# A change to a kernel

A Trainium2 kernel in Tile. Each change is traced through the code before it is run; then its result is given, and at the end why.

## The inputs

From the reference program:

~~~python
D_MODEL = 1024
BATCH = 1
SEQ = 256
DEPTH = 2
N_HEADS = 16
HEAD_DIM = D_MODEL // N_HEADS
N_KV_GROUPS = 4
HEADS_PER_GROUP = N_HEADS // N_KV_GROUPS
N_BRANCH = 3
CMP_LEN = 32
CMP_STRIDE = 16
CMP_HIDDEN = 4 * HEAD_DIM
SLC_LEN = 64
SLC_TOP_N = 16
WINDOW = 512
Q_BLOCK = 64
D_FF = 2816
CONV_WIDTH = 3
RMS_EPS = 1e-6
NEG_INF = -1e30
FORCE_SCORE = 1e30
GRID_W = 64
CTX_LEN = 256
N_MIXERS = 3
Q_BLOCK_2 = 128
ROPE_BASE = 10000.0
NORM_EPS = 1e-6
DIFF_DH = 64
DIFF_HEADS = D_MODEL // (2 * DIFF_DH)
GQA_DH = 128
GQA_HEADS = D_MODEL // GQA_DH
GQA_KV_HEADS = max(GQA_HEADS // 4, 1)
GQA_GROUP = GQA_HEADS // GQA_KV_HEADS
GLA_HEADS = 4
GLA_DK = D_MODEL // 2
GLA_DV = D_MODEL
GLA_DK_H = GLA_DK // GLA_HEADS
GLA_DV_H = GLA_DV // GLA_HEADS
GLA_GATE_RANK = 16
GLA_TAU = 16.0
GLA_CHUNK = 64
FFN_HIDDEN = ((8 * D_MODEL // 3 + 255) // 256) * 256
N_A = len(range(0, DEPTH, N_MIXERS))
N_B = len(range(1, DEPTH, N_MIXERS))
N_C = len(range(2, DEPTH, N_MIXERS))
def setup_inputs(seed=0):
    out = dict(first_inputs(seed))
    for name, value in second_inputs(seed + 1).items():
        if name != "x":
            out[name + "_2"] = value
    return out
def setup_inputs(seed=0):
    import zlib
    import numpy as np
    out = dict(_drawn_inputs(seed))
    spreads = {}
    factors = {'ada_b': 2.814,
     'kv_norm_g': 3.07,
     'kv_ada_b': 8.0,
     'cmp_pos': 3.199,
     'ada_b_2': 5.0,
     'norm1_g_2': 8.0,
     'norm2_g_2': 8.0,
     'diff_q_norm_2': 8.0,
     'diff_k_norm_2': 8.0,
     'diff_lambda_q1_2': 64.0,
     'diff_lambda_k1_2': 64.0,
     'diff_lambda_q2_2': 8.0,
     'diff_lambda_k2_2': 8.0,
     'diff_subln_2': 8.0,
     'gqa_q_norm_2': 8.0,
     'gqa_k_norm_2': 8.0}
    for name, (base, spread) in spreads.items():
        noise = np.random.default_rng([zlib.crc32(name.encode()), seed]).standard_normal(out[name].shape)
        drawn = base * np.exp(spread * noise) if base else spread * noise
        out[name] = jnp.asarray(drawn.astype(out[name].dtype))
    for name, factor in factors.items():
        out[name] = (out[name] * factor).astype(out[name].dtype)
    return out
~~~

## The kernel

This version passes the check below. Parts that the changes do not touch are left out, as marked.

~~~python
import math
from contextlib import ExitStack
import numpy as np
import concourse.bacc as bacc
import concourse.bass as bass
import concourse.tile as tile
from concourse import mybir
from concourse._compat import with_exitstack
from concourse.bass_utils import run_bass_kernel_spmd
from concourse.masks import make_identity
F32 = mybir.dt.float32
BF16 = mybir.dt.bfloat16
F32R = mybir.dt.float32r
AF = mybir.ActivationFunctionType
ALU = mybir.AluOpType
AX = mybir.AxisListType
PSUM = bass.MemoryType.PSUM
P = 128
D = 1024
KT = D // P
T = 256
TT = T // P
FF = 2816
NF = FF // P
EPS = 1e-6
LAMBDA_INIT = 0.8 - 0.6 * math.exp(0.0)
BIG = 1e30
NCMP = 15
COLS = {}
ROWS = {}
def _register(table, names):
    at = 0
    for name, width in names:
        table[name] = (at, width)
        at += width
    return at
NCOL = _register(COLS, [
    ("norm_g", 96), ("kv_norm", 8), ("norm1", 16), ("norm2", 16),
    ("conv", 24), ("ada_b", 144), ("kv_ada_b", 16), ("ada_b2", 96), ("subln", 1), ("pos", 32), ("valid", 2),
])
NROW = _register(ROWS, [
    ("dq", 64), ("dk", 64), ("gq", 128), ("gk", 128), ("lq1", 64), ("lk1", 64), ("lq2", 64), ("lk2", 64),
])
CFG = {"rate": 1.4, "early": 40, "bfill": (5.2, 0.1, 2.6), "kvfill": 5.0, "nsa_fill": 2.6, "diff_fill": 1.0, "diff_mid": 3.0, "rates": {},
       "ctx_at": 0, "order": "a002 a010 a011 b00 b01 a012 a020 a021 a022 k0 k1 a100 a101 a102 a110 a111 a112 "
                             "b02 b03 b04 b05 a120 a121 a122 b10 b11 b12 b13 b14 b15"}
class Slots:
    def __init__(self, src, width=None, n=None):
        if width is None:
            self.parts = src
        else:
            n = n or src.shape[1] // width
            self.parts = [src[:, k * width:(k + 1) * width] for k in range(n)]
        self.i = 0
    def next(self):
        self.i += 1
        return self.parts[(self.i - 1) % len(self.parts)]
class Kern:
    def __init__(self, tc, ctx, I, out, dbg):
        self.tc, self.nc, self.I, self.out, self.dbg = tc, tc.nc, I, out, dbg or {}
        pool = lambda name, bufs, **k: ctx.enter_context(tc.tile_pool(name=name, bufs=bufs, **k))
        self.cp = pool("consts", 1)
        self.rawp = pool("raw", 6)
        self.splitp = pool("split", 4)
        self.arena = pool("arena", 12)
# ... lines 66 to 83 left out
        self.nsa_fill = self.cfg["nsa_fill"]
        self.ahead = None
    def name(self, s):
        self.n += 1
        return f"{s}.{self.ph}.{self.n}"
    def ps(self, shape=(P, 512), tag="ps"):
        return self.psp.tile(list(shape), F32, tag=tag, bufs=6 if tag == "ps" else 2, name=self.name(tag))
    def chunk(self, dt=F32):
        return self.arena.tile([P, 2048], dt, tag="chunk", name=self.name("chunk"))
    def w(self, shape, tag, bufs=None, dt=F32):
        kw = {"bufs": bufs} if bufs else {}
        return self.wk.tile(list(shape), dt, tag=tag, name=self.name(tag), **kw)
    def col(self, name, i=0, n=None):
        at, width = COLS[name]
        n = width if n is None else n
        return self.cols[:, at + i:at + i + n]
    def row(self, name):
        at, width = ROWS[name]
        return self.rows[:, at:at + width]
    def setup(self):
        nc, I = self.nc, self.I
        self.cols = self.cp.tile([P, NCOL], F32, name="cols")
        self.x = self.cp.tile([P, TT, D], F32, name="x")
        self.xc = self.cp.tile([P, TT, D], F32, name="xc")
        nc.sync.dma_start(self.x, I["x"])
        self.srow(0)
        nc.sync.dma_start(self.cols, I["cols"])
        self.ident = self.cp.tile([P, P], F32, name="ident")
        make_identity(nc, self.ident)
        self.epsd = self.cp.tile([P, 1], F32, name="epsd")
        nc.vector.memset(self.epsd, D * EPS)
        self.nhalf = self.cp.tile([P, 16], F32, name="nhalf")
        nc.vector.memset(self.nhalf, -0.5)
    def tick(self, n=1):
        if self.started:
            self.credit += self.cfg["rates"].get(self.ph, self.cfg["rate"]) * n
        for _ in range(2):
            nxt = self.fetched[3] if self.fetched else self.queue[0][3] if self.queue else None
            if self.hold or nxt is None or self.credit < len(nxt):
                return
            self.credit -= len(nxt)
            self.step()
    def fetch(self):
        if not self.queue:
            return None
        src, j, key, conds, vs = self.queue.pop(0)
        return self.raw_half(src[j]), j, key, conds, vs
    def step(self):
        nc = self.nc
        raw, j, key, conds, vs = self.fetched or self.fetch()
        self.fetched = self.fetch()
        if not vs:
            vs.extend(self.cp.tile([P, KT], F32, name=self.name("vec")) for _ in conds)
        for (cond, bias), v in zip(conds, vs):
            junk = self.w([P, D], "vjunk", bufs=1, dt=BF16)
            nc.vector.scalar_tensor_tensor(junk, raw, 1.0, self.srow(cond), op0=ALU.mult, op1=ALU.mult,
                                           accum_out=v[:, j:j + 1])
        if j == KT - 1:
            for i, ((cond, bias), v) in enumerate(zip(conds, vs)):
                nc.vector.tensor_tensor(v, v, bias, op=ALU.add)
                self.vec[key, i] = v
            self.vec[key] = True
    def need(self, key):
        n = 0
        while key not in self.vec:
            assert self.fetched or self.queue, key
            self.step()
            n += 1
        if n:
            self.forced.append((self.ph, key, n))
        return self.vec[key]
    def peek(self):
        if self.ahead is None and self.filler is not None:
            self.advance()
        return self.ahead
    def advance(self):
        ph, self.ph = self.ph, "ctx"
        try:
            self.ahead = next(self.filler)
        except StopIteration:
            self.ahead = self.filler = None
        self.ph = ph
    def fd(self, us):
        while us > 0 and self.peek() is not None:
            us -= self.ahead[1]
            self.advance()
    def fa(self):
        if self.side is not None:
            try:
                next(self.side)
                return
            except StopIteration:
                self.side = None
        nxt = self.peek()
        if nxt is not None and (nxt[0] == "a" or nxt[0] == "p" and self.run_p):
            self.advance()
    def raw_half(self, src):
        t = self.rawp.tile([P, 1024], F32, tag="raw", name=self.name("raw"))
        wdt = 1
        for z in src.shape[1:]:
            wdt *= z
        dst = t[:, :wdt]
        if len(src.shape) == 3:
            dst = dst.rearrange("p (a b) -> p a b", a=src.shape[1])
        self.nc.sync.dma_start(dst, src)
        return t
    def raw_slab(self, src):
        return [self.raw_half(src[:, 0:1024]), self.raw_half(src[:, 1024:2048])]
    def split(self, src, width=1024):
        hi = self.splitp.tile([P, 1024], F32R, tag="whi", name=self.name("whi"))
        lo = self.splitp.tile([P, 1024], F32R, tag="wlo", name=self.name("wlo"))
        self.nc.scalar.copy(hi[:, :width], src)
        self.nc.vector.tensor_tensor(lo[:, :width], src, hi[:, :width].bitcast(F32), op=ALU.subtract)
        return hi, lo
    def slab(self, src):
        if not isinstance(src, tuple):
            src = (src[:, 0:1024], src[:, 1024:2048])
        with self.tc.high_priority(offset=self.early):
            out = [self.split(self.raw_half(z)) for z in src]
        self.tick()
        return out
    def gemv(self, src, key, conds):
        vs = []
        self.queue.extend((src, j, key, conds, vs) for j in range(KT))
    def first_ffn(self, g, win):
        nc, I = self.nc, self.I
        srow = self.srow(0)
        xn = self.chunk().rearrange("p (t d) -> p t d", t=TT)
        for t in range(TT):
            r = self.norm_r(self.x, t)
            nc.scalar.activation(xn[:, t], self.x[:, t], AF.Copy, scale=r)
        xT = self.chunk().rearrange("p (k t) -> p k t", k=KT)
        for q in range(4):
            ps = self.ps([P, 2, T])
            for k in range(2):
                for t in range(TT):
                    kt = 2 * q + k
                    nc.tensor.transpose(ps[:, k, t * P:(t + 1) * P], xn[:, t, kt * P:(kt + 1) * P], self.ident)
            nc.scalar.activation(xT[:, 2 * q:2 * q + 2], ps, AF.Copy, scale=math.sqrt(D))
        hi = self.chunk(F32R).rearrange("p (k t) -> p k t", k=KT)
        lo = self.chunk(F32R).rearrange("p (k t) -> p k t", k=KT)
        ab = self.cp.tile([P, KT, 2], F32, name=self.name("AB"))
        ws, pss = [], []
        def unit(s, k):
            ks = slice(k * P, (k + 1) * P)
            for half in range(2):
                whi, wlo = ws[s][half]
                out = pss[s][half]
                mm = nc.tensor.matmul
                mm(out, whi[:, ks], hi[:, k], start=(k == 0), stop=False)
                mm(out, whi[:, ks], lo[:, k], start=False, stop=False)
                mm(out, wlo[:, ks], hi[:, k], start=False, stop=(k == KT - 1))
        done = 0
        for item in "AAWAWAWAWAAA":
            if item == "W":
                s = len(ws)
                whi, wlo = self.chunk(F32R), self.chunk(F32R)
                for half in range(2):
                    c = slice(half * 1024, (half + 1) * 1024)
                    raw = self.raw_half(win[s][:, c])
                    nc.scalar.copy(whi[:, c], raw)
                    nc.vector.tensor_tensor(wlo[:, c], raw, whi[:, c].bitcast(F32), op=ALU.subtract)
                ws.append([(whi[:, h * 1024:(h + 1) * 1024], wlo[:, h * 1024:(h + 1) * 1024]) for h in range(2)])
                pss.append([self.ps([P, T], "ps" if s < 3 else "fps") for _ in range(2)])
                for k in range(done):
                    unit(s, k)
                continue
            k = done
            a, b = ab[:, k, 1:2], ab[:, k, 0:1]
            for v in range(2):
                raw = self.raw_half(I["ada_w"][v][k])
                junk = self.w([P, D], "vjunk", bufs=1, dt=BF16)
                nc.vector.scalar_tensor_tensor(junk, raw, 1.0, srow, op0=ALU.mult, op1=ALU.mult,
                                               accum_out=ab[:, k, v:v + 1])
            bb, ba = (self.col("ada_b", v * 8 + k, 1) for v in range(2))
            nc.vector.tensor_tensor(b, b, bb, op=ALU.add)
            nc.vector.tensor_scalar(a, a, ba, 1.0, op0=ALU.add, op1=ALU.add)
            nc.vector.tensor_tensor(a, a, g[:, k:k + 1], op=ALU.mult)
            tmp = self.w([P, T], "htmp", bufs=2)
            nc.vector.tensor_scalar(tmp, xT[:, k], a, b, op0=ALU.mult, op1=ALU.add)
            nc.scalar.copy(hi[:, k], tmp)
            nc.vector.tensor_tensor(lo[:, k], tmp, hi[:, k].bitcast(F32), op=ALU.subtract)
            done += 1
            for s in range(len(ws)):
                unit(s, k)
        hid = self.hid4()
        for s in range(4):
            self.swiglu(*pss[s], hid[s])
        self.hT = (hi, lo)
        return self.hT, hid
    def swiglu(self, gate, up, dst):
        nc = self.nc
        sg = self.w([P, T], "sg", bufs=2)
        nc.scalar.activation(sg, gate, AF.Silu)
        nc.vector.tensor_tensor(sg, sg, up, op=ALU.mult)
        self.put(dst, sg)
    def srow(self, cond):
        if cond not in self.srows:
            t = self.cp.tile([P, D], F32, name=f"srow{cond}")
            self.nc.sync.dma_start(t, self.I["crow"][cond:cond + 1, :].to_broadcast([P, D]))
            self.nc.scalar.activation(t, t, AF.Silu)
            self.srows[cond] = t
        return self.srows[cond]
    def ab(self, key_shift, key_scale, g, i=0):
        self.need(key_shift)
        self.need(key_scale)
        a = self.cp.tile([P, KT], F32, name=self.name("A"))
        self.nc.vector.scalar_tensor_tensor(a, self.vec[key_scale, i], 1.0, g, op0=ALU.add, op1=ALU.mult)
        return a, self.vec[key_shift, i]
    def grow(self, key, g=None, weight=1.0, i=0, tag="ps"):
        nc = self.nc
        self.need(key)
        v = self.vec[key, i]
        if g is not None:
            gc = self.w([P, KT], "gcol")
            nc.vector.scalar_tensor_tensor(gc, v, weight, g, op0=ALU.mult, op1=ALU.mult)
            v = gc
        ps = self.ps([KT, P], tag)
        nc.tensor.transpose(ps, v, self.ident)
        vt = self.w([P, P], "diag", bufs=4)[:KT]
        nc.scalar.copy(vt, ps)
        row = self.dram.tile([KT, P], F32, name=self.name("row"))
        nc.scalar.dma_start(row, vt)
        G = self.w([P, D], "G", bufs=2)
# ... lines 308 to 310 left out
    def rstd(self, ss, n, scale, eps_col=None, out=None):
        nc = self.nc
        v = self.w([P, n], "rv", bufs=4)
        if eps_col is None:
            nc.vector.tensor_scalar(v, ss, scale, EPS, op0=ALU.mult, op1=ALU.add)
        else:
            nc.vector.scalar_tensor_tensor(v, ss, scale, eps_col, op0=ALU.mult, op1=ALU.add)
        r = out if out is not None else self.w([P, n], "rr", bufs=4)
        nc.gpsimd.tensor_tensor(r, v, self.nhalf[:, 0:n], op=ALU.pow)
        return r
    def stats(self, x, t):
        nc = self.nc
        junk = self.w([P, 512], "junk", bufs=1, dt=BF16)
        ss = self.w([P, 2], "ss", bufs=4)
        for c in range(2):
            nc.scalar.activation(junk, x[:, t, c * 512:(c + 1) * 512], AF.Square, accum_out=ss[:, c:c + 1])
        return ss
    def rsum(self, ss):
        g = self.nc.gpsimd
        r = self.w([P, 1], "rr", bufs=4)
        v = self.w([P, 1], "rv", bufs=4)
        g.tensor_tensor(v, ss[:, 0:1], self.epsd, op=ALU.add)
        g.tensor_tensor(v, v, ss[:, 1:2], op=ALU.add)
        g.tensor_tensor(r, v, self.nhalf[:, 0:1], op=ALU.pow)
        return r
    def norm_r(self, x, t):
        return self.rsum(self.stats(x, t))
    def boundary(self, x, ab, post=None, f1=0.0, f2=0.0, f3=0.0):
        diags = []
        for t in range(TT):
            if post is not None:
                post(t)
            diags.append(self.norm_r(x, t))
        self.hold = True
        self.fd(f1)
        gen = self.norm_T(x, diags, ab, "ps")
        next(gen)
        self.fd(f2)
        for _ in gen:
# ... lines 350 to 352 left out
        return self.hT
    def norm_T(self, x, diags, ab, tag, step_kt=False):
        nc = self.nc
        hi = self.chunk(F32R).rearrange("p (k t) -> p k t", k=KT)
        lo = self.chunk(F32R).rearrange("p (k t) -> p k t", k=KT)
        step = 4 if tag == "ps" else 1
        rb = None
        for base in range(0, 4, step):
            pss = [self.ps(tag=tag) for _ in range(step)]
            ks = range(2 * base, 2 * (base + step))
            for t in range(TT):
                for kt in ks:
                    p = pss[kt // 2 - base]
                    o = (kt % 2) * T + t * P
                    nc.tensor.transpose(p[:, o:o + P], x[:, t, kt * P:(kt + 1) * P], self.ident)
            if rb is None:
                yield
                rp = self.ps([P, T], tag)
                for t in range(TT):
                    nc.tensor.matmul(rp[:, t * P:(t + 1) * P], diags[t].to_broadcast([P, P]), self.ident,
                                     start=True, stop=True)
                rb = self.w([P, T], "rb", bufs=1)
                nc.scalar.activation(rb, rp, AF.Copy, scale=math.sqrt(D))
                if callable(ab):
                    ab = ab()
                a, b = ab
            for kt in ks:
                if step_kt:
                    yield
                src = pss[kt // 2 - base][:, (kt % 2) * T:(kt % 2 + 1) * T]
                tmp = self.w([P, T], "htmp", bufs=2)
                nc.vector.scalar_tensor_tensor(tmp, src, a[:, kt:kt + 1], rb, op0=ALU.mult, op1=ALU.mult)
                nc.scalar.activation(hi[:, kt, :], tmp, AF.Identity, bias=b[:, kt:kt + 1])
                nc.vector.scalar_tensor_tensor(lo[:, kt, :], tmp, b[:, kt:kt + 1], hi[:, kt, :].bitcast(F32),
                                               op0=ALU.add, op1=ALU.subtract)
            if base + step < 4:
                yield
        self.hT = (hi, lo)
    def hid8(self):
        hi = self.chunk(F32R).rearrange("p (k t) -> p k t", k=8)
        lo = self.chunk(F32R).rearrange("p (k t) -> p k t", k=8)
        return [(hi[:, k, :], lo[:, k, :]) for k in range(8)]
    def hid4(self):
        c = self.chunk(F32R).rearrange("p (k t) -> p k t", k=8)
        return [(c[:, k, :], c[:, 4 + k, :]) for k in range(4)]
    def put(self, dst, src, scale=None):
        nc = self.nc
        hi, lo = dst
        if scale is None:
            nc.scalar.copy(hi, src)
            nc.vector.tensor_tensor(lo, src, hi.bitcast(F32), op=ALU.subtract)
        else:
            nc.scalar.activation(hi, src, AF.Copy, scale=scale)
            nc.vector.scalar_tensor_tensor(lo, src, scale, hi.bitcast(F32), op0=ALU.mult, op1=ALU.subtract)
    def mm3(self, out, shi, slo, mhi, mlo, first, last):
        mm = self.nc.tensor.matmul
        mm(out, shi, mhi, start=first, stop=False)
        mm(out, shi, mlo, start=False, stop=False)
        mm(out, slo, mhi, start=False, stop=last)
    def b_tile(self, ps, h, w):
        hhi, hlo = h
        whi, wlo = w
        for kt in range(KT):
            self.mm3(ps, whi[:, kt * P:(kt + 1) * P], wlo[:, kt * P:(kt + 1) * P], hhi[:, kt, :], hlo[:, kt, :],
                     kt == 0, kt == KT - 1)
    def a_step(self, acc, kx, w, first, last, t):
        mm = self.nc.tensor.matmul
        khi, klo = kx
        whi, wlo = w
        sl = slice(t * P, (t + 1) * P)
        for c in range(len(acc)):
            cs = slice(c * 512, (c + 1) * 512)
            mm(acc[c], khi[:, sl], whi[:, cs], start=first, stop=False)
            mm(acc[c], khi[:, sl], wlo[:, cs], start=False, stop=False)
        for c in range(len(acc)):
            cs = slice(c * 512, (c + 1) * 512)
            mm(acc[c], klo[:, sl], whi[:, cs], start=False, stop=last)
    def a_block(self, tiles, src, tag="ps", label=None):
        acc = [self.ps(tag=tag) for _ in range(TT)]
        for s in range(2):
            for half in range(2):
# ... lines 434 to 437 left out
                for k in range(2 * half, 2 * half + 2):
                    kt = 4 * s + k
                    ww = tuple(z[:, (k % 2) * 512:(k % 2 + 1) * 512] for z in w[half])
                    for t in range(TT):
                        self.a_step([acc[t]], tiles[kt], ww, kt == 0, kt == KT - 1, t)
        self.acc2 = acc
    def block(self, tiles, src):
        for _ in self.a_block(tiles, src):
            pass
        return self.acc2
    def proj_gen(self, tiles, src, pre, mid=None):
        pre()
        accs = [None, None]
        for s in range(2):
            for b in range(2):
                if s == 0:
                    accs[b] = [self.ps() for _ in range(TT)]
                elif b == 1 and mid is not None:
                    mid(accs[0])
                w = self.slab(src[2 * b + s])
                for half in range(2):
                    for k in range(2 * half, 2 * half + 2):
                        kt = 4 * s + k
                        ww = tuple(z[:, (k % 2) * 512:(k % 2 + 1) * 512] for z in w[half])
                        for t in range(TT):
                            self.a_step([accs[b][t]], tiles[kt], ww, kt == 0, kt == KT - 1, t)
                    yield
        self.acc4 = [[accs[0][t], accs[1][t]] for t in range(TT)]
    def proj(self, gen):
        for _ in gen:
            pass
        return self.acc4
    def ffn_in(self, h, src, dst, tag="ps", label=None):
        nc = self.nc
        if label is not None:
            yield label
        g, u = self.slab(src)
        ps = self.ps(tag=tag)
        self.b_tile(ps[:, 0:T], h, g)
        yield label
        self.b_tile(ps[:, T:2 * T], h, u)
        self.swiglu(ps[:, 0:T], ps[:, T:2 * T], dst)
    def ffn(self, h, win, wout, before_last, hid=None):
        acc = None
        ready = hid is not None
        if hid is None:
            hid = self.hid4()
        for j in range(0, NF, 4):
            n = min(4, NF - j)
            if j + n == NF:
                before_last()
            for k in range(0 if j == 0 and ready else n):
                for _ in self.ffn_in(h, win[j + k], hid[k]):
                    self.fa()
                self.fa()
            if acc is None:
                acc = [[self.ps() for _ in range(2)] for _ in range(TT)]
            last = j + n == NF
            if last:
                w = self.slab(wout[j // 2])
                for t in range(TT):
                    for k in range(n):
                        self.a_step(acc[t], hid[k], w[k], False, k == n - 1, t)
            else:
                for k in range(n):
                    if k % 2 == 0:
                        w = self.slab(wout[(j + k) // 2])
                    for t in range(TT):
                        self.a_step(acc[t], hid[k], w[k % 2], j + k == 0, False, t)
                    self.fa()
        return acc
    def post1(self, x, acc, G, t):
        nc = self.nc
        ss = self.w([P, 2], "ss", bufs=4)
        junk = self.w([P, 512], "junk", bufs=1, dt=BF16)
        for c in range(2):
            nc.scalar.activation(junk, acc[t][c], AF.Square, accum_out=ss[:, c:c + 1])
            nc.vector.tensor_tensor(acc[t][c], acc[t][c], G[:, c * 512:(c + 1) * 512], op=ALU.mult)
        r = self.rsum(ss)
        for c in range(2):
            xs = x[:, t, c * 512:(c + 1) * 512]
            nc.vector.scalar_tensor_tensor(xs, acc[t][c], r, xs, op0=ALU.mult, op1=ALU.add)
    def post2(self, x, src, G, t, cs):
        nc = self.nc
        for z, c in zip(src, cs):
            nc.vector.tensor_tensor(z, z, G[:, c * 512:(c + 1) * 512], op=ALU.mult)
        for z, c in zip(src, cs):
            xs = x[:, t, c * 512:(c + 1) * 512]
            nc.vector.tensor_tensor(xs, xs, z, op=ALU.add)
    def conv_mixer(self, h, before_last):
        nc, I = self.nc, self.I
# ... lines 529 to 532 left out
        for s in range(12):
            for half in self.slab(I["a_w_in"][s]):
                parts.append(half)
                if len(parts) < 3:
                    continue
# ... lines 538 to 546 left out
                y, z = sl.next(), sl.next()
                nc.vector.tensor_scalar(y, v, self.col("conv", 16 + j, 1), None, op0=ALU.mult)
                nc.vector.scalar_tensor_tensor(y[:, 1:], v[:, :T - 1], self.col("conv", 8 + j, 1), y[:, 1:],
                                               op0=ALU.mult, op1=ALU.add)
                nc.vector.scalar_tensor_tensor(y[:, 2:], v[:, :T - 2], self.col("conv", j, 1), y[:, 2:],
                                               op0=ALU.mult, op1=ALU.add)
                nc.vector.tensor_tensor(z, y, pb[:, 0:T], op=ALU.mult)
                self.put(hid[j], z)
# ... lines 555 to 557 left out
    def kv_proj(self, h):
        nc, I = self.nc, self.I
# ... lines 560 to 567 left out
        cts = Slots(r1[:, 1024:2048], T)
        nc.sync.dma_start(self.w2, I["cmp_w2"])
        k2 = self.chunk()
        self.kv2 = [k2[:, i * 1024:(i + 1) * 1024].rearrange("p (g t) -> p g t", g=4) for i in range(2)]
        for s in range(4):
            for half, w in enumerate(self.slab(I["kv_b"][s])):
# ... lines 574 to 584 left out
                nc.vector.tensor_copy(dst[64:128, 2 * gp + 1, 0:T - 1], ps[64:128, 1:T])
                nc.sync.dma_start(dst[64:128, 2 * gp, 0:T - 1], ct[0:64, 1:T])
                nc.sync.dma_start(dst[0:64, 2 * gp + 1, :], ct[64:128, :])
        acc = self.block(self.tiles_of(h), I["kv_v"])
        for t in range(TT):
            nc.scalar.copy(self.vn[:, t, :], acc[t])
    def kv_cmp(self):
        nc, I = self.nc, self.I
# ... lines 593 to 597 left out
        for i in range(2):
            for j in range(16):
                nc.scalar.activation(bt[:, j], self.kv2[i][:, :, 2 * j:2 * j + 16 * (NCMP - 1) + 1:16], AF.Identity,
                                     bias=self.col("pos", 16 * i + j, 1))
                if i == 1 and j % 4 == 3:
                    yield
            raws = self.raw_slab(I["cmp_w1"][2 * i]) + self.raw_slab(I["cmp_w1"][2 * i + 1])
            yield
            ps = self.ps([P, 2, n4])
            for m in range(2):
                for j in range(16):
                    o = (j % 4) * 256 + m * P
                    nc.tensor.matmul(ps[:, m, :], raws[j // 4][:, o:o + P], bt[:, j].rearrange("p g n -> p (g n)"),
                                     start=(j == 0), stop=(j == 15))
            tt = self.w([P, 512], "misc", bufs=1)
            t1 = tt[:, 0:2 * n4].rearrange("p (m n) -> p m n", m=2)
            t2 = tt[:, 256:256 + 2 * n4].rearrange("p (m n) -> p m n", m=2)
            nc.scalar.activation(t1, ps, AF.Square)
            nc.vector.tensor_scalar(t1, t1, 0.044715, 1.0, op0=ALU.mult, op1=ALU.add)
            nc.vector.tensor_tensor(t1, t1, ps, op=ALU.mult)
            nc.scalar.activation(t2, t1, AF.Tanh, scale=math.sqrt(2.0 / math.pi))
            nc.vector.scalar_tensor_tensor(t2, t2, 1.0, ps, op0=ALU.add, op1=ALU.mult)
            t2 = t2.rearrange("p m (g n) -> p m g n", g=4)
            yield
            yield
            if i == 0:
# ... lines 624 to 626 left out
                for par in range(2):
                    for gp in range(2):
                        for m in range(2):
                            nc.tensor.matmul(pk[64 * par:64 * par + 64, gp, :], self.w2[:, 0, m, :],
                                             hk[:, m, 2 * gp + par, :], start=(m == 0), stop=(m == 1))
                for par in range(2):
                    hs = slice(64 * par, 64 * par + 64)
                    nc.scalar.copy(self.kcT[hs, :, par, :], pk[hs])
            else:
                for rep in range(4):
                    nc.vector.tensor_scalar(pad[:, :, :, rep, 0:NCMP], t2, 0.5, None, op0=ALU.mult)
# ... lines 638 to 644 left out
        nc, I = self.nc, self.I
# ... lines 646 to 659 left out
        ps = self.ps([48, T])
        for kt in range(KT):
# ... lines 662 to 664 left out
        nc.scalar.activation(gt, ps, AF.Tanh, scale=0.5)
# ... lines 666 to 698 left out
        def cmp_T():
            for t, pc in enumerate(pcl):
                ps = self.ps([P, 4, P])
                for g in range(4):
                    par, gp = g % 2, g // 2
                    s0 = par * 8 + gp * 4
                    nc.tensor.transpose(ps[:, g, :], pc[:, s0:s0 + 4, :].rearrange("p a b -> p (a b)"), self.ident)
                nc.scalar.copy(pcT[:, :, t * P:(t + 1) * P], ps)
# ... lines 707 to 785 left out
        nc, I = self.nc, self.I
# ... lines 787 to 834 left out
    def tr_to(self, dst, src, nblk, tag="ps"):
        nc = self.nc
        ps = self.ps([P, nblk, P], tag)
        for j in range(nblk):
            nc.tensor.transpose(ps[:, j, :], src[:, j * P:(j + 1) * P], self.ident)
        nc.scalar.copy(dst, ps)
    def tiles_of(self, h):
        return [(h[0][:, kt, :], h[1][:, kt, :]) for kt in range(KT)]
# ... lines 843 to 857 left out
        def flush():
            for dst, o in pend:
                self.tr_to(dst, o, 4, tag)
        return flush
    def lam(self):
        nc = self.nc
        es = []
        for q, k in (("lq1", "lk1"), ("lq2", "lk2")):
            j = self.w([P, T], "htmp", bufs=2)[:, 0:64]
            s = self.cp.tile([P, 1], F32, name=self.name("ls"))
# ... lines 868 to 872 left out
        lam = self.cp.tile([P, 1], F32, name=self.name("lam"))
# ... lines 874 to 876 left out
        self.subl = self.cp.tile([P, 1], F32, name="subl")
# ... lines 878 to 931 left out
        def stage_d(h):
            ps = self.ps([P, T], tag)
            for t in range(TT):
                on, dg = state.pop(("o", h, t))
                nc.tensor.matmul(ps[:, t * P:(t + 1) * P], on, dg, start=True, stop=True)
            self.put(hid[h], ps, scale=self.subl)
# ... lines 938 to 950 left out
    def gqa_kv(self, tmp, outs, acc, keysT, vals, off, tabs, tag):
        nc = self.nc
        pend = []
        for t in range(TT):
            src = acc[t]
            nc.scalar.copy(vals[:, off // P + t, :], src[:, 256:512])
            o = self.head_norm(tmp, outs, src[:, 0:256], 2, 128, self.row("gk"), tabs[1] if tabs else None, t, None, True)
            pend.append((keysT[:, :, off + t * P:off + (t + 1) * P], o))
        def flush():
            for dst, o in pend:
                self.tr_to(dst, o, 2, tag)
        return flush
# ... lines 963 to 978 left out
        def stage_b(h, t):
            e, dg = state.pop((h, t))
            if t == 0:
                state["at", h] = ats.next().rearrange("p (k t) -> p k t", k=4)
            at = state["at", h]
            pt = self.ps([P, 4, P])
            for kb in range(4):
                nc.tensor.matmul(pt[:, kb, :], e[:, kb * P:(kb + 1) * P], dg, start=True, stop=True)
            nc.scalar.copy(at[:, :, t * P:(t + 1) * P], pt)
        def stage_c(h):
            at = state.pop(("at", h))
            o = self.ps([P, T])
            kvh = h // 4
            for kb in range(4):
                nc.tensor.matmul(o, vals[:, kb, kvh * P:(kvh + 1) * P], at[:, kb, :], start=(kb == 0), stop=(kb == 3))
            self.put(hid[h], o)
# ... lines 995 to 1003 left out
    def n1(self, l):
        return self.col("norm1", 8 * l, 8)
    def n2(self, l):
        return self.col("norm2", 8 * l, 8)
    def late_setup(self):
        nc, I = self.nc, self.I
        nc.sync.dma_start(self.xc, I["ctx"])
        self.rows = self.cp.tile([P, 384], F32, name="rows")
        nc.sync.dma_start(self.rows, I["rows"][:, 0:384].to_broadcast([P, 384]))
        self.lrows = self.w([P, 512], "misc", bufs=1)[:, 0:256]
        nc.sync.dma_start(self.lrows, I["rows"][:, 384:640].to_broadcast([P, 256]))
        self.lam()
    def ctx_stream(self):
        nc, I = self.nc, self.I
# ... lines 1018 to 1021 left out
        ab = self.ab(("b", 0, 0), ("b", 0, 1), self.n1(0), i=1)
        for _ in self.norm_T(self.xc, diags, ab, tag):
# ... lines 1024 to 1028 left out
        rq = self.cp.tile([P, TT, 16], F32, name="rqc")
# ... lines 1030 to 1046 left out
        self.kvd = self.dram.tile([2, P, 2048], F32, name="kvd")
# ... lines 1048 to 1050 left out
        G = self.grow(("b", 0, 2), i=1)
# ... lines 1052 to 1056 left out
        ab = self.ab(("b", 0, 3), ("b", 0, 4), self.n2(0), i=1)
        yield "d", 1.7
        G = self.grow(("b", 0, 5), i=1)
        for _ in self.norm_T(self.xc, diags, ab, tag):
# ... lines 1061 to 1091 left out
        ab = self.ab(("b", 1, 0), ("b", 1, 1), self.n1(1), i=1)
        for _ in self.norm_T(self.xc, diags, ab, tag):
# ... lines 1094 to 1100 left out
    def dump(self, key, ap):
        if key in self.dbg:
            self.nc.sync.dma_start(self.dbg[key], ap)
    def queue_vecs(self):
        I = self.I
        def a(l, s, v):
            i = l * 9 + s * 3 + v
            self.gemv(I["ada_w"][i], ("a", l, s, v), [(0, self.col("ada_b", i * 8, 8))])
        def b(l, v):
            bias = self.col("ada_b2", (l * 6 + v) * 8, 8)
            conds = [(1, bias), (2, bias)] if (l == 0 or v < 2) else [(1, bias)]
            self.gemv(I["ada_w2"][l * 6 + v], ("b", l, v), conds)
        def kv(q):
            self.gemv(I["kv_ada_w"][q], ("kv", q), [(0, self.col("kv_ada_b", 8 * q, 8))])
        for item in self.cfg["order"].split():
            {"a": a, "b": b, "k": kv}[item[0]](*[int(z) for z in item[1:]])
    def run(self):
        nc, I = self.nc, self.I
# ... lines 1119 to 1126 left out
        for n, (l, s) in enumerate(seq):
            self.ph = f"a{l}{s}"
            got = {}
            def before_last():
                if n == self.cfg["ctx_at"]:
                    self.filler = self.ctx_stream()
                    self.fd(2.5)
                got["G"] = self.grow(("a", l, s, 2), gpost(l, s), (0.5 if s != 1 else 1.0) * math.sqrt(D))
                if (l, s) == (0, 2):
                    got["ab"] = self.ab(("kv", 0), ("kv", 1), self.col("kv_norm"))
                    got["ab2"] = self.ab(("a", 1, 0, 0), ("a", 1, 0, 1), gpre(1, 0))
                elif n + 1 < len(seq):
                    l2, s2 = seq[n + 1]
                    got["ab"] = self.ab(("a", l2, s2, 0), ("a", l2, s2, 1), gpre(l2, s2))
                else:
                    got["ab"] = self.ab(("b", 0, 0), ("b", 0, 1), self.n1(0))
            if s == 1:
                acc = self.conv_mixer(h, before_last) if l == 0 else self.nsa(h, before_last)
            else:
                f = l * 2 + (s // 2)
                acc = self.ffn(h, I["ffn_w_in"][f * NF:(f + 1) * NF], I["ffn_w_out"][f * 11:(f + 1) * 11], before_last,
                               hid if n == 0 else None)
            h = self.boundary(self.x, got["ab"], lambda t: self.post1(self.x, acc, got["G"], t), *self.cfg["bfill"])
            self.dump(f"x_{l}_{s}", self.x)
            if (l, s) == (0, 2):
# ... lines 1152 to 1162 left out
    def second(self, h):
        nc, I = self.nc, self.I
# ... lines 1165 to 1169 left out
        rq = self.cp.tile([P, TT, 16], F32, name="rqx")
# ... lines 1171 to 1180 left out
        kc, vc = self.chunk(), self.chunk()
        nc.sync.dma_start(kc, self.kvd[0])
        nc.sync.dma_start(vc, self.kvd[1])
        kc, vc = kc.rearrange("p (h t) -> p h t", h=8), vc.rearrange("p (t d) -> p t d", t=TT)
        hid = self.hid8()
# ... lines 1186 to 1189 left out
        def post_at(t, *cs):
            self.post2(self.x, [got["acc"][t][c] for c in cs], got["G"], t, cs)
        def pre(key, l, gn, n_):
            def f():
                got["G"] = self.grow(key)
                got["ab"] = self.ab(("b", l, gn), ("b", l, gn + 1), n_)
            return f
        def mid(b0):
            for t in range(TT):
                self.post2(self.x, [b0[t]], got["G"], t, [0])
        pg = self.proj_gen(hid, I["diff_w_out"], pre(("b", 0, 2), 0, 3, self.n2(0)), mid)
        for n, _ in enumerate(self.diff_attend(es, ats, ons, qT, rq, [(kc, vc), (kT, vals)], "ps", hid)):
            if n in (45, 46):
                next(pg)
            else:
                self.fd(self.cfg["diff_fill"])
        got["acc"] = self.proj(pg)
        h = self.boundary(self.x, got["ab"], lambda t: post_at(t, 1), *self.cfg["bfill"])
        self.dump("y_0_0", self.x)
        self.ph = "bffn0"
        def before_last():
            got["G"] = self.grow(("b", 0, 5))
            got["ab"] = self.ab(("b", 1, 0), ("b", 1, 1), self.n1(1))
        def post(t):
            post_at(t, 0, 1)
        got["acc"] = self.ffn(h, I["ffn_w_in"][4 * NF:5 * NF], I["ffn_w_out"][44:55], before_last)
        h = self.boundary(self.x, got["ab"], post, 1e9)
        self.dump("y_0_1", self.x)
        self.ph = "gqa"
        tabs = self.rope_tables(Slots(self.chunk(), 512), "rope128", 128, ("gq", "gk"))
        qT = self.chunk().rearrange("p (h t) -> p h t", h=8)
        rq = self.cp.tile([P, TT, 8], F32, name="grq")
# ... lines 1222 to 1224 left out
        def gqa_q(c, acc):
            pend = []
            for t in range(TT):
                rr = rq[:, t, 4 * c:4 * c + 4]
                o = self.head_norm(tmp, outs, acc[t], 4, 128, self.row("gq"), tabs[0], t, rr, False)
                nc.vector.tensor_scalar(rr, rr, 128.0 ** -0.5, None, op0=ALU.mult)
                pend.append((qT[:, 4 * c:4 * c + 4, t * P:(t + 1) * P], o))
            def flush():
                for dst, o in pend:
                    self.tr_to(dst, o, 4)
            return flush
# ... lines 1236 to 1243 left out
        for n, _ in enumerate(self.gqa_attend(es, ats, qT, rq, self.gkT, self.gv, hid)):
# ... lines 1245 to 1250 left out
        got["acc"] = self.proj(pg)
        h = self.boundary(self.x, got["ab"], lambda t: post_at(t, 1))
        self.dump("y_1_0", self.x)
        self.ph = "bffn2"
        def before_last2():
            got["G"] = self.grow(("b", 1, 5))
        got["acc"] = self.ffn(h, I["ffn_w_in"][5 * NF:6 * NF], I["ffn_w_out"][55:66], before_last2)
        for t in range(TT):
            post(t)
            nc.sync.dma_start(self.out[:, t, :], self.x[:, t, :])
def host_layout(a):
    f = lambda z: np.ascontiguousarray(z)
    def amm(w):
        k, n = w.shape
        per = 2048 // n
        return w.reshape(k // (P * per), per, P, n).transpose(0, 2, 1, 3).reshape(-1, P, 2048)
    def ffin(w):
        return w.reshape(KT, P, 2, NF, P).transpose(3, 1, 2, 0, 4).reshape(NF, P, 2048)
    def btiles(w):
        t = w.reshape(KT, P, -1, P).transpose(2, 1, 0, 3).reshape(-1, P, 1024)
        return t.reshape(-1, 2, P, 1024).transpose(0, 2, 1, 3).reshape(-1, P, 2048)
    def blocks(w):
        return np.concatenate([amm(w[:, i:i + 512]) for i in range(0, w.shape[1], 512)])
    def vecs(w):
        return w.reshape(D, -1, KT, P).transpose(1, 2, 3, 0)
    def colv(v):
        v = v.reshape(-1, KT, P)
        return v.transpose(2, 0, 1).reshape(P, -1)
    o = {}
    toks = lambda x: f(x.reshape(TT, P, D).transpose(1, 0, 2))
    o["x"] = toks(a["x"])
    o["crow"] = f(np.stack([a["c"].reshape(D), a["c_2"].reshape(D), a["c_ctx_2"].reshape(D)]))
    o["ctx"] = toks(a["ctx_2"])
    o["ada_w"] = f(np.concatenate([vecs(a["ada_w"][l]) for l in range(2)]))
    o["kv_ada_w"] = f(vecs(a["kv_ada_w"]))
    o["ada_w2"] = f(np.concatenate([vecs(a["ada_w_2"][l]) for l in range(2)]))
    o["ffn_w_in"] = f(np.concatenate([ffin(a["ffn_w_in"][l, i]) for l in range(2) for i in range(2)] + [ffin(a["ffn_w_gu_2"][l]) for l in range(2)]))
    o["ffn_w_out"] = f(np.concatenate([amm(a["ffn_w_out"][l, i]) for l in range(2) for i in range(2)]
                                         + [amm(a["ffn_w_down_2"][l]) for l in range(2)]))
    dw = a["diff_w_in_2"][0]
    o["diff_w_in"] = f(blocks(dw))
    o["diff_w_out"] = f(blocks(a["diff_w_out_2"][0]))
    gw = a["gqa_w_in_2"][0]
    o["gqa_q"] = f(blocks(gw[:, :D]))
    o["gqa_kv"] = f(amm(gw[:, D:]))
    o["gqa_w_out"] = f(blocks(a["gqa_w_out_2"][0]))
    for dh in (64, 128):
        half = dh // 2
        inv = (np.float32(10000.0) ** (-np.arange(0, half, 2, dtype=np.float32) / np.float32(half))).astype(np.float32)
        pr, pc = np.arange(T) // 64, np.arange(T) % 64
        ang = [p.astype(np.float32)[:, None] * inv[None, :] for p in (pr, pc)]
        ang = np.concatenate([ang[0], ang[0], ang[1], ang[1]], axis=1)
        sign = np.tile(np.repeat(np.array([-1.0, 1.0], np.float32), dh // 4), 2)
        cs = np.stack([np.cos(ang), np.sin(ang) * sign]).astype(np.float32)
        o[f"rope{dh}"] = f(cs.reshape(2, TT, P, dh).transpose(2, 0, 1, 3))
    o["a_w_in"] = f(btiles(a["a_w_in"][0].reshape(D, 3, KT, P).transpose(0, 2, 1, 3).reshape(D, 3 * D)))
    o["a_w_out"] = f(blocks(a["a_w_out"][0]))
    kvw = a["kv_w"].reshape(D, 3, 2, 256)
    o["kv_b"] = f(btiles(np.concatenate([kvw[:, 0, 0], kvw[:, 0, 1], kvw[:, 1, 0], kvw[:, 2, 0]], axis=1)))
    o["kv_v"] = f(amm(np.concatenate([kvw[:, 1, 1], kvw[:, 2, 1]], axis=1)))
    o["cmp_w1"] = f(a["cmp_w1"].reshape(4, 8, P, 256).transpose(0, 2, 1, 3).reshape(4, P, 2048))
    o["cmp_w2"] = f(a["cmp_w2"].reshape(2, 2, P, 64).transpose(2, 0, 1, 3))
    bw = a["b_w_in"][0]
    qw = bw[:, :D].reshape(D, 2, 2, 4, 64).transpose(0, 1, 3, 2, 4).reshape(D, D)
    o["b_w_in"] = f(btiles(qw))
    o["b_gate"] = f(bw[:, D:].reshape(KT, P, 3, 2, 2, 4).transpose(1, 0, 2, 4, 3, 5).reshape(P, 384))
    o["b_w_out"] = f(blocks(a["b_w_out"][0].reshape(2, 2, 4, 64, D).transpose(0, 2, 1, 3, 4).reshape(D, D)))
    tq = np.arange(T).reshape(TT, P).T
    dd = tq[:, :, None] - np.arange(T)[None, None, :]
    o["dist"] = f(np.where(dd >= 0, dd, BIG).astype(np.float32))
    dc = tq[:, :, None] - (np.arange(NCMP) * 16 + 31)[None, None, :]
    dc = np.where(dc >= 0, dc, BIG).astype(np.float32)
    slopes = np.exp2(-8.0 * np.arange(1, 17, dtype=np.float32) / 16).astype(np.float32)
    slopes = slopes.reshape(2, 2, 4).transpose(1, 0, 2).reshape(2, 8)
    o["ctab"] = f(-(slopes[None, None, :, :, None] * dc[:, :, None, None, :]))
    pos = a["cmp_pos"].reshape(2, 16, P).transpose(2, 0, 1).reshape(P, 32)
    valid = np.ones((P, 2), np.float32)
    valid[:31, 0] = 0.0
    parts = {
        "norm_g": colv(a["norm_g"]),
        "kv_norm": colv(a["kv_norm_g"]), "norm1": colv(a["norm1_g_2"]), "norm2": colv(a["norm2_g_2"]),
        "conv": colv(a["a_conv"][0]), "ada_b": colv(a["ada_b"]), "kv_ada_b": colv(a["kv_ada_b"]),
        "ada_b2": colv(a["ada_b_2"]), "subln": a["diff_subln_2"].reshape(P, 1), "pos": pos, "valid": valid,
    }
    o["cols"] = f(np.concatenate([parts[n] for n in COLS], axis=1))
    rows = {
        "dq": a["diff_q_norm_2"], "dk": a["diff_k_norm_2"], "lq1": a["diff_lambda_q1_2"], "lk1": a["diff_lambda_k1_2"],
        "lq2": a["diff_lambda_q2_2"], "lk2": a["diff_lambda_k2_2"], "gq": a["gqa_q_norm_2"], "gk": a["gqa_k_norm_2"],
    }
    o["rows"] = f(np.concatenate([rows[n].reshape(1, -1) for n in ROWS], axis=1))
    return o
@with_exitstack
def body(ctx, tc, I, out, dbg=None, stop=None):
    k = Kern(tc, ctx, I, out, dbg)
    k.stop = stop
    k.run()
def kernel(**inputs):
    arrays = host_layout({k: np.asarray(v) for k, v in inputs.items()})
    nc = bacc.Bacc("TRN2", target_bir_lowering=False, num_devices=1)
    I = {k: nc.dram_tensor("in_" + k, v.shape, F32, kind="ExternalInput").ap() for k, v in arrays.items()}
    out = nc.dram_tensor("out", (P, TT, D), F32, kind="ExternalOutput").ap()
    with tile.TileContext(nc) as tc:
        body(tc, I, out)
    r = run_bass_kernel_spmd(nc, [{"in_" + k: v for k, v in arrays.items()}], core_ids=[0])
    got = r.results[0]["out"]
    return np.ascontiguousarray(got.transpose(1, 0, 2)).reshape(1, T, D)
~~~

## The check

Each version is built for the chip and then run in the instruction-level simulator with its race detector on. The run must end, and the outputs must be finite and agree with the reference within bounds. A version can fail by a data race, a semaphore race, a deadlock, NaN or inf, wrong values, a read of memory that it has not written, or a refusal by the build. The simulator fills memory that was never written with NaN and refuses most reads of bytes that still belong to an earlier tile. Tile gives a tile its slot at its first write; tiles of one tag take their slots in the order in which the code first writes them, while other ready work may be reordered; a deadlock over slots is found when the kernel is built. The race detector takes semaphore waits and drains, with what follows from them, as order. Queue order serves between TensorE's matmuls and transposes, except in the row-tile case below; on another engine it does not order a compute instruction's write after an earlier compute instruction's read, whatever the distance. It also counts as data races, when nothing orders them, two engines on one PSUM bank and 32-partition quadrant, reads included; two matmuls from different row tiles of one tiling mode into one bank and quadrant; and two Pool instructions in which different Q7 cores both read or both write the same 16 partitions, the cores being counted from each operand's start partition. A wait on an engine's compute instruction covers its earlier compute instructions. Most reads of SBUF or PSUM bytes last written under another tensor's name are refused, padding included.

## Change 1, to the kernel above

~~~diff
--- before.py
+++ after.py
@@ -35,7 +35,7 @@
         at += width
     return at
 NCOL = _register(COLS, [
-    ("norm_g", 96), ("kv_norm", 8), ("norm1", 16), ("norm2", 16),
+    ("c", 8), ("norm_g", 96), ("kv_norm", 8), ("norm1", 16), ("norm2", 16),
     ("conv", 24), ("ada_b", 144), ("kv_ada_b", 16), ("ada_b2", 96), ("subln", 1), ("pos", 32), ("valid", 2),
 ])
 NROW = _register(ROWS, [
@@ -105,9 +105,9 @@
         self.cols = self.cp.tile([P, NCOL], F32, name="cols")
         self.x = self.cp.tile([P, TT, D], F32, name="x")
         self.xc = self.cp.tile([P, TT, D], F32, name="xc")
-        nc.sync.dma_start(self.x, I["x"])
         self.srow(0)
         nc.sync.dma_start(self.cols, I["cols"])
+        nc.sync.dma_start(self.x, I["x"])
         self.ident = self.cp.tile([P, P], F32, name="ident")
         make_identity(nc, self.ident)
         self.epsd = self.cp.tile([P, 1], F32, name="epsd")
@@ -208,6 +208,8 @@
     def first_ffn(self, g, win):
         nc, I = self.nc, self.I
         srow = self.srow(0)
+        scol = self.cp.tile([P, KT], F32, name="scol")
+        nc.scalar.activation(scol, self.col("c"), AF.Silu)
         xn = self.chunk().rearrange("p (t d) -> p t d", t=TT)
         for t in range(TT):
             r = self.norm_r(self.x, t)
@@ -234,7 +236,7 @@
                 mm(out, whi[:, ks], lo[:, k], start=False, stop=False)
                 mm(out, wlo[:, ks], hi[:, k], start=False, stop=(k == KT - 1))
         done = 0
-        for item in "AAWAWAWAWAAA":
+        for item in "AAWAWAWAAAA":
             if item == "W":
                 s = len(ws)
                 whi, wlo = self.chunk(F32R), self.chunk(F32R)
@@ -244,19 +246,22 @@
                     nc.scalar.copy(whi[:, c], raw)
                     nc.vector.tensor_tensor(wlo[:, c], raw, whi[:, c].bitcast(F32), op=ALU.subtract)
                 ws.append([(whi[:, h * 1024:(h + 1) * 1024], wlo[:, h * 1024:(h + 1) * 1024]) for h in range(2)])
-                pss.append([self.ps([P, T], "ps" if s < 3 else "fps") for _ in range(2)])
+                pss.append([self.ps([P, T], "ps" if s < 2 else "fps") for _ in range(2)])
                 for k in range(done):
                     unit(s, k)
                 continue
             k = done
             a, b = ab[:, k, 1:2], ab[:, k, 0:1]
-            for v in range(2):
-                raw = self.raw_half(I["ada_w"][v][k])
-                junk = self.w([P, D], "vjunk", bufs=1, dt=BF16)
-                nc.vector.scalar_tensor_tensor(junk, raw, 1.0, srow, op0=ALU.mult, op1=ALU.mult,
-                                               accum_out=ab[:, k, v:v + 1])
+            raw = self.raw_half(I["ada_w"][0][k])
+            ps = self.ps([P, 1])
+            for kt in range(KT):
+                nc.tensor.matmul(ps, raw[:, kt * P:(kt + 1) * P], scol[:, kt:kt + 1], start=(kt == 0),
+                                 stop=(kt == KT - 1))
             bb, ba = (self.col("ada_b", v * 8 + k, 1) for v in range(2))
-            nc.vector.tensor_tensor(b, b, bb, op=ALU.add)
+            nc.vector.tensor_tensor(b, ps, bb, op=ALU.add)
+            raw = self.raw_half(I["ada_w"][1][k])
+            junk = self.w([P, D], "vjunk", bufs=1, dt=BF16)
+            nc.vector.scalar_tensor_tensor(junk, raw, 1.0, srow, op0=ALU.mult, op1=ALU.mult, accum_out=a)
             nc.vector.tensor_scalar(a, a, ba, 1.0, op0=ALU.add, op1=ALU.add)
             nc.vector.tensor_tensor(a, a, g[:, k:k + 1], op=ALU.mult)
             tmp = self.w([P, T], "htmp", bufs=2)
@@ -267,7 +272,7 @@
             for s in range(len(ws)):
                 unit(s, k)
         hid = self.hid4()
-        for s in range(4):
+        for s in range(3):
             self.swiglu(*pss[s], hid[s])
         self.hT = (hi, lo)
         return self.hT, hid
@@ -486,7 +491,7 @@
             n = min(4, NF - j)
             if j + n == NF:
                 before_last()
-            for k in range(0 if j == 0 and ready else n):
+            for k in range(3 if j == 0 and ready else 0, n):
                 for _ in self.ffn_in(h, win[j + k], hid[k]):
                     self.fa()
                 self.fa()
@@ -1282,6 +1287,7 @@
     o["crow"] = f(np.stack([a["c"].reshape(D), a["c_2"].reshape(D), a["c_ctx_2"].reshape(D)]))
     o["ctx"] = toks(a["ctx_2"])
     o["ada_w"] = f(np.concatenate([vecs(a["ada_w"][l]) for l in range(2)]))
+    o["ada_w"][0] = a["ada_w"][0][:, :D].reshape(KT, P, KT, P).transpose(2, 1, 0, 3).reshape(KT, P, D)
     o["kv_ada_w"] = f(vecs(a["kv_ada_w"]))
     o["ada_w2"] = f(np.concatenate([vecs(a["ada_w_2"][l]) for l in range(2)]))
     o["ffn_w_in"] = f(np.concatenate([ffin(a["ffn_w_in"][l, i]) for l in range(2) for i in range(2)] + [ffin(a["ffn_w_gu_2"][l]) for l in range(2)]))
@@ -1327,7 +1333,7 @@
     valid = np.ones((P, 2), np.float32)
     valid[:31, 0] = 0.0
     parts = {
-        "norm_g": colv(a["norm_g"]),
+        "c": colv(a["c"]), "norm_g": colv(a["norm_g"]),
         "kv_norm": colv(a["kv_norm_g"]), "norm1": colv(a["norm1_g_2"]), "norm2": colv(a["norm2_g_2"]),
         "conv": colv(a["a_conv"][0]), "ada_b": colv(a["ada_b"]), "kv_ada_b": colv(a["kv_ada_b"]),
         "ada_b2": colv(a["ada_b_2"]), "subln": a["diff_subln_2"].reshape(P, 1), "pos": pos, "valid": valid,
~~~

### Trace

1. The diff, in order.
   - `COLS` gains ("c", 8) at the front, so `NCOL` goes from 451 to 459 and every other offset moves by 8.
   - `setup` issues the `x` DMA after `srow(0)` and `cols`.
   - `first_ffn` adds `scol` [P, 8] in `consts`, written by a Silu of `col("c")`.
   - The item string becomes "AAWAWAWAAAA".
   - The accumulator tag switches to "fps" at s = 2.
   - The shift vector comes from eight matmuls into `self.ps([P, 1])`, then an add of `bb`. The scale vector keeps the vector-engine reduction with `accum_out=a`.
   - `swiglu` covers three `hid` entries, and `ffn` starts at k = 3 for j = 0.
   - The host rewrites `o["ada_w"][0]` and adds `parts["c"]`.

2. Column offsets. 96+8+16+16+24+144+16+96+1+32+2 = 451, and 8 more gives 459. `o["cols"]` is concatenated by `for n in COLS`, so the host order follows the table, and `col()` reads its offset from the same table. `colv(a["c"])` reshapes to (1, 8, 128) and transposes to (128, 1, 8), then (128, 8): entry [p, kt] = c[kt*128+p]. Width 8 matches the registration. The DRAM tensor takes its shape from the array, hence [128, 459], equal to the tile. Consistent.

3. `setup` order. Does anything read `x` before it lands? `norm_r(self.x, t)` in `first_ffn` reads the same tile under the same name, and Tile places a wait from the tracked write. The three DMAs have distinct destinations. `srow(0)` writes `srow0` by DMA, then Silu in place, as before. `xc` is still first written in `late_setup`.

4. `scol`. The activation reads `self.cols[:, 0:8]`, written by the `cols` DMA in `setup`, and writes all of [P, 8]. Its readers use `scol[:, kt:kt+1]` for kt = 0..7, all inside it. The call order in `run` is partly left out; `first_ffn` already read `self.col("ada_b", ...)`, which needs the same `cols` load. The growth is 32 B for `cols` and 32 B for `scol` per partition; the total cannot be formed from the printed lines.

5. The matmul's algebra. out[m] = sum over p of raw[p, kt*128+m] * scol[p, kt], summed over kt. The host takes `a["ada_w"][0][:, :D]` as [kt, p, k, m] and transposes with (2, 1, 0, 3) to [k, p, kt, m]; reshaped, element [k][p, kt*128+m] = W[kt*128+p, k*128+m]. So out[m] = sum over d of W[d, k*128+m] * silu(c[d]). The old layout from `vecs` had [v][k][p][d] = W[d, v*1024+k*128+p], whose v = 0 slice is exactly columns 0..1023, reduced against silu of crow row 0, which is `a["c"]`. Same number. Trips k = 0, k = 4 and k = 7 differ only in the column block, 0, 512 and 896.

6. Can the host assignment fail? The left side has shape (8, 128, 1024), the right `reshape(KT, P, D)` the same. `np.concatenate` makes a fresh writable array even where its inputs came from read-only arrays, and `ascontiguousarray` keeps or copies it. It holds.

7. Does another reader still expect the old layout of entry 0? `queue_vecs` indexes `i = l*9+s*3+v`; i = 0 needs item `a000`. `order` starts with a002, a010, a011 and has neither a000 nor a001. Entry 1 keeps the old layout and is read by the unchanged form of reduction. No printed reader of entry 0 is left behind.

8. Operand legality. `raw` and `scol` are both F32 in SBUF, stationary [128, 128], moving [128, 1], output F32 in PSUM of one column, inside a bank. `kv_cmp` uses F32 `raws` the same way, though with more columns. `tensor_tensor(b, ps, bb)` has one PSUM input and one SBUF input and an SBUF output; the Trainium skill's PSUM page permits at most one PSUM tensor input on VectorE. `raw_half(I["ada_w"][0][k])` fills all 1024 columns, and kt = 7 reads 896..1023.

9. Accumulation flags. The [P, 1] group opens with `start=(kt == 0)` and closes at kt = 7. Could it clear bits of an open `pss` group? The skill's PSUM page says the start clears one 2 KiB bank over the written quadrants; PSUM tiles are padded to a bank, so `ps` and each `pss` entry never share one. The `unit` groups stay open across A items in their own banks. Their first matmul is always k = 0: at W, `for k in range(done)` begins at 0, and later A items add k = 2, 3 and so on, with `stop` at k = 7.

10. Slots of "ps", six. The four xT tiles are released by their scalar copies. A0 and A1 take and release one each. W0 holds two, A2 takes one, W1 makes four held. A3 takes a fifth and releases it after the `b` add. W2 takes both "fps" slots. A4..A7 rotate over the two remaining. Would a strict rotation land on a held slot? Counting 0..5: xT 0-3, A0 4, A1 5, W0 0-1, A2 2, W1 3-4, A3 5, A4 slot 0, still held until `swiglu`. That would be a deadlock. However, allocation is from the free pool, and `ffn` itself holds four `acc` slots over many `ffn_in` tiles, which a strict rotation could not survive in the version that passes. Two free slots suffice, since the VectorE add that releases one depends only on its own eight matmuls.

11. Does PE order wedge? The gemv for k precedes `unit(s, k)`, and `unit` waits for `hi`/`lo`, derived from `a` and `b` of that k. No matmul waits for a later PE instruction. For W2, `unit(2, 0..3)` needs only arrived weights. "fps" has no other printed user before `before_last` starts `ctx_stream`.

12. Items. A count: 2+1+1+4 = 8, so `done` reaches 8 and `ab` is complete. W count 3 matches `range(3)` in `swiglu`. Arena: xn, xT, hi, lo, six weight chunks and `hid` make 11 of 12, down from 13 requests.

13. The raw tag. Each A still allocates two raw tiles; the first is read by TensorE, the second by VectorE. A DMA reusing the first waits on the matmuls that Tile tracks as accessors. With six slots, first writes in code order, no read waits for a later raw.

14. `ffn` with `ready`: j = 0 runs k = 3 only, writing `hid[3]` through `ffn_in(h, win[3], hid[3])` before `a_step` reads it. `swiglu` writes both hi and lo of `hid[3]`, at indices 3 and 7 of the chunk. `h` remains alive, since j = 4 already needed it. Its "ps" tile waits on at most the four `pss` releases, which come earlier in code. `self.fa()` with `filler` and `side` both None would do nothing; their initial values are partly left out. `tick` may call `step`, whose sources and rows exist; extra credit only moves queued vectors earlier, and `need` steps on demand.

15. Weighing. The riskiest new access is the [P, 1] PSUM group rotating beside four held "ps" tiles; it closes on `"ps" if s < 2 else "fps"`, which leaves two free slots, with free-pool allocation. Next is the transposed weight layout, closed by the index match in step 5. Residual doubt is SBUF space and unseen lines of `run`. The forecast is a pass.

Verdict before the run: it passes the check (chance of passing: 88 in 100).

### Result

The version passed the check.

## Why change 1 passed

A near version deadlocked:

~~~text
DeadlockException: Deadlock detected!
Tile ps.a00.57_341 (needed by I-342, InstMatmult from kernel.py::258) is waiting for a slot of tag 'ps' of pool 'psum' (bufs=6); all of that tag's slots are held by ps.a00.32_197, ps.a00.33_198, ps.a00.43_249, ps.a00.44_250, ps.a00.54_313, ps.a00.55_314.
Tile fps.ctx.400_2256 (needed by I-2257, InstMatmult from kernel.py::372) is waiting for a slot of tag 'fps' of pool 'psum' (bufs=2); all of that tag's slots are held by fps.a00.65_389, fps.a00.66_390.
[cut]
~~~

From that version to this one:

~~~diff
--- before.py
+++ after.py
@@ -237,5 +237,5 @@
                 mm(out, wlo[:, ks], hi[:, k], start=False, stop=(k == KT - 1))
         done = 0
-        for item in "AAWAWAWAWAAA":
+        for item in "AAWAWAWAAAA":
             if item == "W":
                 s = len(ws)
@@ -247,5 +247,5 @@
                     nc.vector.tensor_tensor(wlo[:, c], raw, whi[:, c].bitcast(F32), op=ALU.subtract)
                 ws.append([(whi[:, h * 1024:(h + 1) * 1024], wlo[:, h * 1024:(h + 1) * 1024]) for h in range(2)])
-                pss.append([self.ps([P, T], "ps" if s < 3 else "fps") for _ in range(2)])
+                pss.append([self.ps([P, T], "ps" if s < 2 else "fps") for _ in range(2)])
                 for k in range(done):
                     unit(s, k)
@@ -273,5 +273,5 @@
                 unit(s, k)
         hid = self.hid4()
-        for s in range(4):
+        for s in range(3):
             self.swiglu(*pss[s], hid[s])
         self.hT = (hi, lo)
@@ -492,5 +492,5 @@
             if j + n == NF:
                 before_last()
-            for k in range(0 if j == 0 and ready else n):
+            for k in range(3 if j == 0 and ready else 0, n):
                 for _ in self.ffn_in(h, win[j + k], hid[k]):
                     self.fa()
~~~

The change puts a new tile, `ps = self.ps([P, 1])`, into every A item, in the tag that also holds the open accumulators. It could most easily have broken there. `"ps" if s < 2 else "fps"` keeps four of six "ps" slots held and two free; the third pair fills both "fps" slots. Each [P, 1] tile frees its slot at `nc.vector.tensor_tensor(b, ps, bb, op=ALU.add)`, which waits only on its own eight matmuls.

The near version had `s < 3`. After its third W, six accumulators held every "ps" slot, and the message names six `a00` holders. The next A item, k = 4, needed `ps.a00.57`. Those accumulators are released only by `swiglu`, after `unit(s, 7)`, which needs the shift of k = 7 and so every later A tile: a cycle. Its `fps.ctx` line, waiting on `fps.a00.65` and `fps.a00.66`, is likely a consequence, since the fourth pair took "fps".

With `s < 2`, a fourth W would ask for four "fps" slots of two, so the item string drops to three W. `range(3)` and `range(3 if j == 0 and ready else 0, n)` then give the fourth hidden tile to `ffn_in`. The slot counts come from the code and the message.

The trace in hindsight. The forecast was right. Step 10 decided it: four slots held, two free, each [P, 1] tile released by an add that depends on its own matmuls. The near run supports that account by showing all six slots held.

Its strict-rotation count (A4 on slot 0) recounts correctly, and it rightly set that reading aside for the free pool, resting on `ffn` holding four `acc` slots. Steps 2 and 12 also recount: 451 to 459 columns, 11 arena chunks against 13 before.

Steps 4 and 14 rested partly on left-out lines: the `run` call order, and the initial `filler` and `side`. The pass settles the residual doubts over SBUF space and `run` for build and simulator; on a chip, not run.

To carry over. When a loop gains a temporary PSUM tile in a tag whose accumulators stay open until the loop ends, count the slots held at each later trip and check that one stays free, and that whatever releases the temporary does not depend on those accumulators closing.
